# A change to a kernel

A Trainium2 kernel in raw Bass. Each change is traced through the code before it is run; then its result is given, and at the end why.

## The inputs

From the reference program:

~~~python
D_MODEL = 1024
BATCH = 1
SEQ = 512
DEPTH = 2
N_MIXERS = 2
N_RET = (DEPTH + 1) // 2
N_S5 = DEPTH // 2
RET_HEADS = 4
RET_DK = D_MODEL // RET_HEADS
RET_DV = 2 * RET_DK
RET_QK = RET_HEADS * RET_DK
RET_V = RET_HEADS * RET_DV
RET_PROJ = 2 * RET_QK + 2 * RET_V
RET_CHUNK = 128
ROPE_BASE = 10000.0
S5_GROUP = 16
S5_GROUPS = D_MODEL // S5_GROUP
S5_STATE = 64
DT_MIN = 1e-3
DT_MAX = 1e-1
D_FF = 2816
CONV_W = 3
EPS = 1e-6
GRID_W = 64
CTX_LEN = 256
N_FOURIER_GROUPS = 4
FOURIER_GROUP_DIM = D_MODEL // 8
FOURIER_WIDTH = N_FOURIER_GROUPS * FOURIER_GROUP_DIM
N_SGU_HEADS = 4
SGU_HEAD_DIM = D_MODEL // 8
SGU_WIDTH = N_SGU_HEADS * SGU_HEAD_DIM
CHUNK = 128
EVEN_IN_WIDTH = FOURIER_WIDTH + 2 * SGU_WIDTH
EVEN_OUT_WIDTH = FOURIER_WIDTH + SGU_WIDTH
NA_HEADS = 16
NA_HEAD_DIM = D_MODEL // NA_HEADS
WIN_H = 8
WIN_W = 16
N_MOD = 6
NEG_INF = -1e30
N_EVEN = (DEPTH + 1) // 2
N_ODD = DEPTH // 2
_drawn_inputs = setup_inputs
def setup_inputs(seed=0):
    out = dict(first_inputs(seed))
    for name, value in second_inputs(seed + 1).items():
        if name != "x":
            out[name + "_2"] = value
    return out
def setup_inputs(seed=0):
    import zlib
    import numpy as np
    out = dict(_drawn_inputs(seed))
    spreads = {}
    factors = {'s5_lam_re': 8.0,
     's5_c_im': 2.816,
     'ffn_conv_b': 5.138,
     'even_b_s_2': 3.402,
     'odd_q_g_2': 8.0,
     'odd_k_g_2': 8.0,
     'odd_rpb_2': 8.0,
     'ffn_conv_b_2': 8.0}
    for name, (base, spread) in spreads.items():
        noise = np.random.default_rng([zlib.crc32(name.encode()), seed]).standard_normal(out[name].shape)
        drawn = base * np.exp(spread * noise) if base else spread * noise
        out[name] = __import__('jax').numpy.asarray(drawn.astype(out[name].dtype))
    for name, factor in factors.items():
        out[name] = (out[name] * factor).astype(out[name].dtype)
    return out
~~~

## The kernel

This version passes the check below. Parts that the changes do not touch are left out, as marked.

~~~python
import math
from contextlib import ExitStack
import numpy as np
import concourse.bass as bass
from concourse import mybir
F = mybir.dt.float32
R = mybir.dt.float32r
I32 = mybir.dt.int32
ALU = mybir.AluOpType
ACT = mybir.ActivationFunctionType
AX = mybir.AxisListType.X
P = 128
L = 512
LC = 256
NF = 22
EPS = 1e-6
# ... lines 17 to 19 left out
for _name, _w in [("adab0", 48), ("adab1", 48), ("adab2", 48), ("adab3", 48),
                  ("n1g0", 8), ("n1g1", 8), ("n2g0", 8), ("n2g1", 8), ("fng", 8),
                  ("cw0", 66), ("cw1", 66), ("cw2", 66), ("cw3", 66),
                  ("cb0", 22), ("cb1", 22), ("cb2", 22), ("cb3", 22),
                  ("s5d", 8), ("qg", 1), ("kg", 1), ("lre", 32), ("lim", 32), ("ldt", 32)]:
    PV[_name] = _n
    _n += _w
NPV = _n
CC = {}
_n = 0
for _name, _w in [("one1024", 128), ("one512", 128), ("blk64", 128), ("ident", 128), ("ones", 128), ("invf", 1), ("eps", 1), ("halves", 1)]:
    CC[_name] = _n
    _n += _w
NCC = _n
W_FFN = {0: 64, 1: 154, 2: 240, 3: 338}
W_S5, W_GLU = 130, 138
W_EVEN, W_EVENV, W_EVENO = 220, 228, 232
W_Q, W_K, W_V, W_O = 306, 314, 322, 330
def w_ret(h):
    return 0 if h == 0 else 12 + 16 * (h - 1)
# ... lines 40 to 42 left out
    def __init__(self, handle, step=1):
        self.h = handle
        self.step = step
        self.n = 0
        self.at = {}
# ... lines 48 to 51 left out
    def up(self, *names):
        self.n += self.step
        for name in names:
            assert self.known or name not in self.at, name
            assert not self.known or self.at[name] == self.n, name
            self.at[name] = self.n
        return self.h, self.step
    def mark(self, name):
        self.at[name] = self.n
    def of(self, name):
        if not self.known:
            return self.h, self.at.get(name, 0)
        return self.h, self.at[name]
    def now(self):
        return self.h, self.n
class Nothing:
    def then_inc(self, h, k):
        return self
class Engine:
# ... lines 71 to 73 left out
    def wait_ge(self, h, v):
        if v > self.waited.get(id(h), 0):
            self.waited[id(h)] = v
            if self.e is not None:
                self.e.wait_ge(h, v)
    def matmul(self, *a, **k):
        return Nothing() if self.e is None else self.e.matmul(*a, **k)
    def transpose(self, *a, **k):
        return Nothing() if self.e is None else self.e.transpose(*a, **k)
    def activation(self, *a, **k):
        return Nothing() if self.e is None else self.e.activation(*a, **k)
    def tensor_tensor(self, *a, **k):
        return Nothing() if self.e is None else self.e.tensor_tensor(*a, **k)
# ... lines 87 to 90 left out
    def tensor_scalar(self, *a, **k):
        return Nothing() if self.e is None else self.e.tensor_scalar(*a, **k)
    def scalar_tensor_tensor(self, *a, **k):
        return Nothing() if self.e is None else self.e.scalar_tensor_tensor(*a, **k)
# ... lines 95 to 98 left out
    def reciprocal(self, *a, **k):
        return Nothing() if self.e is None else self.e.reciprocal(*a, **k)
    def memset(self, *a, **k):
        return Nothing() if self.e is None else self.e.memset(*a, **k)
    def dma_start(self, *a, **k):
        return Nothing() if self.e is None else self.e.dma_start(*a, **k)
class Space:
    pass
def build(nc, d):
    top = ExitStack()
    with top:
        sems = [0]
        def sem(name):
            sems[0] += 1
            return top.enter_context(nc.semaphore(f"{name}_{sems[0]}"))
        vec, act, pool, pe = (Done(sem(f"{n}_done")) for n in ("vec", "act", "pool", "pe"))
        every = [vec, act, pool, pe]
        def landing(name):
            every.append(Done(sem(f"{name}_landed"), 16))
            return every[-1]
        BK = [top.enter_context(nc.psum_tensor(f"bk{i}", [P, 512], F)) for i in range(8)]
        B0 = (nc.sbuf_base + 511) // 512 * 512
        END = nc.sbuf_usable_end
        def at(name, off, shape, dt=F):
            size = 4
            for n in shape[1:]:
                size *= n
            assert B0 + off + size <= END, (name, B0 + off + size - END)
            return nc.alloc_sbuf_tensor_at(name, list(shape), dt, offset=B0 + off)
        NR, NH, NA = 4, 3, 2
        X = at("X", 0, [P, 8, L])
        HH = at("HH", 16384, [P, 8, L], R)
        HL = at("HL", 32768, [P, 8, L], R)
        nst = at("nst", 49152, [P, 128])
        raw = [at(f"raw{i}", 49664 + 4096 * i, [P, 1024]) for i in range(NR)]
        wh = [at(f"wh{i}", 66048 + 4096 * i, [P, 1024], R) for i in range(NH)]
        wl = [at(f"wl{i}", 78336 + 4096 * i, [P, 1024], R) for i in range(NH)]
        MODREG = 90624
        ar = [at(f"ar{i}", MODREG + 4096 * i, [P, 1024]) for i in range(NA)]
# ... lines 138 to 152 stand in the diff
        cssq = at("cssq", CS + 4096, [P, LC])
        crs = at("crs", CS + 5120, [P, LC])
        Z = 141312
        def vec_of(name, i=0, n=1):
            return pv[:, PV[name] + i:PV[name] + i + n]
        def con(name):
            w = {"invf": 1, "eps": 1, "halves": 1}.get(name, 128)
            return cst[:, CC[name]:CC[name] + w]
        def mod(ms, part, j):
            return mods[:, ms, 8 * part + j:8 * part + j + 1]
        d_pv, d_cst = landing("pv"), landing("cst")
        d_x = [landing("x") for _ in range(2)]
# ... lines 165 to 171 stand in the diff
        def open_units(tag, w0, n):
            u0 = units.n
            units.n += n
            if not pe.known:
                base[tag] = u0
                plan.extend(range(w0, w0 + n))
            assert base[tag] == u0
            return u0
        def last_unit(tag, m, nk):
            return base[tag] + ((m + 1) * nk - 1) // 8
        bank = [None] * 8
# ... lines 183 to 188 left out
        def gemm(e, tag, w0, n_out, nk, xh, xl, xw, t, banks, frees, pair=False, hn=None, after_pair=lambda: None):
            u0 = open_units(tag, w0, (n_out * nk + 7) // 8)
            m0 = 0
            if pair and hn is not None:
                m0 = 2
                for which, k in AHEAD:
                    e.wait_ge(*(act.of(("hh", hn.tag, k)) if which == "high" else vec.of(("h", hn.tag, k))))
# ... lines 196 to 256 left out
        def gemm_tok(e, tag, w0, n_tt, xh, xl, xw, banks, frees):
            u0 = open_units(tag, w0, 4)
# ... lines 259 to 284 left out
        def run(g):
            for _ in g:
                pass
        split = Space()
        def hi(e, u):
            while split.hi <= min(u, len(plan) - 1):
                i = split.hi
                split.hi += 1
                e.wait_ge(*d_raw[i % NR].of(("w", i)))
                if i >= NH:
                    e.wait_ge(*pe.of(("unit", i - NH)))
                e.activation(wh[i % NH][:, :], raw[i % NR][:, :], ACT.Copy).then_inc(*act.up(("hi", i)))
        def lo(e, u, sums=True):
            while split.lo <= min(u, len(plan) - 1):
                i = split.lo
                split.lo += 1
                e.wait_ge(*d_raw[i % NR].of(("w", i)))
                e.wait_ge(*act.of(("hi", i)))
                if i >= NH:
                    e.wait_ge(*pe.of(("unit", i - NH)))
                e.tensor_tensor(wl[i % NH][:, :], raw[i % NR][:, :], wh[i % NH][:, :].bitcast(F), ALU.subtract).then_inc(*vec.up(("lo", i)))
                feed.append(("w", i))
                if sums:
                    mod_steps(e)
# ... lines 309 to 312 left out
        MODS = [(layer, f) for layer in range(4) for f in range(48)]
        mm_ = Space()
# ... lines 315 to 320 left out
        def mod_step(e):
# ... lines 322 to 324 left out
            mm_.n += 1
            layer, f = MODS[n]
            if layer < 2:
                sets = [(layer, 0)]
            elif layer == 2:
# ... lines 330 to 340 stand in the diff
                last.then_inc(*vec.up(("ttr", n, len(sets) - 1 - q)))
            feed.append(("a", n))
            if f % 8 == 7:
                part = f // 8
                for ms, c in sets:
                    dst = mods[:, ms, 8 * part:8 * part + 8]
                    e.wait_ge(*d_pv.of("pv"))
                    e.wait_ge(*vec.now())
                    add = e.tensor_tensor(dst, dst, vec_of(f"adab{layer}", 8 * part, 8), ALU.add)
                    if part in (1, 4):
                        add.then_inc(*vec.up())
                        e.wait_ge(*vec.now())
                        if layer < 2:
                            add = e.tensor_scalar(dst, dst, 1.0, None, ALU.add)
                        else:
                            gain = vec_of(("n1g" if part == 1 else "n2g") + str(layer - 2), 0, 8)
                            add = e.scalar_tensor_tensor(out=dst, in0=dst, scalar=1.0, in1=gain, op0=ALU.add, op1=ALU.mult)
                    add.then_inc(*vec.up(("mod", ms, part)))
        def need_mod(e, ms, part):
            layer = {0: 0, 1: 1, 2: 2, 4: 2, 3: 3, 5: 3}[ms]
            while mm_.n <= layer * 48 + 8 * part + 7:
                mod_step(e)
            e.wait_ge(*vec.of(("mod", ms, part)))
        st_ = Space()
        st_.n = 0
        def norm(tag, src, t, hh, hl, ms, parts, war, direct=False, columns=False, b=5, wide=False):
# ... lines 367 to 374 left out
            n.st = nst[:, st_.n:st_.n + n.nt]
            st_.n += n.nt
            return n
        def token_sums(e, b, src, w, start, stop, c0=0):
            for tt in range(src.shape[1] // 128):
# ... lines 380 to 385 stand in the diff
            return mm
        def norm_square(e, n, j, done, name):
            e.wait_ge(*done.of(name))
            dst = n.ssq if j == 0 and not n.direct else n.tm[j % 2]
            if j == 0:
                for other, before in n.war:
                    e.wait_ge(*other.of(before))
            elif n.direct:
                if j > 1:
                    e.wait_ge(*pe.of(("ss", n.tag, j - 2)))
            elif j > 2:
                e.wait_ge(*pool.of(("ss", n.tag, j - 2)))
            e.activation(dst[:, :n.t], n.src[:, j, :n.t], ACT.Square).then_inc(*act.up(("sq", n.tag, j)))
        def norm_add(e, n, j):
            e.wait_ge(*act.of(("sq", n.tag, j)))
            e.wait_ge(*pool.now())
            e.tensor_tensor(n.ssq[:, :n.t], n.ssq[:, :n.t], n.tm[j % 2][:, :n.t], ALU.add).then_inc(*pool.up(("ss", n.tag, j)))
        def busy(e, n, b=7):
            claim(e, b)
            for _ in range(n):
                e.matmul(BK[b][:, 0:128], con("ident"), cst[:, 0:128], start=True, stop=True)
            bank[b] = None
        def norm_sum(e, n, b, between=4):
# ... lines 409 to 420 stand in the diff
                return
            added = 6 if n.wide and n is not n_f0 else 5
            e.wait_ge(*pool.of(("ss", n.tag, added)))
            token_sums(e, b, n.ssq[:, :n.t], w, True, False)
            if n.wide:
                busy(e, between)
            for j in range(added + 1, 8):
                e.wait_ge(*act.of(("sq", n.tag, j)))
                mm = token_sums(e, b, n.tm[j % 2][:, :n.t], w, False, j == 7)
            mm.then_inc(*pe.up(("ms", n.tag)))
        def norm_turn(e, n, b, last=None):
            if n.wide:
                busy(e, 3)
            e.wait_ge(*vec.of(("rs", n.tag)))
            spread(e, b, n.st, n.nt).then_inc(*pe.up(("turned", n.tag)))
            assert n.b == b
            bank[b] = (vec, last or ("xs", n.tag, 7))
            if n.wide:
                busy(e, 7)
        def norm_root(e, n, b):
            e.wait_ge(*d_cst.of("cst"))
            e.wait_ge(*pe.of(("ms", n.tag)))
            e.activation(n.st, BK[b][:, :n.nt], ACT.Sqrt, bias=con("eps"), scale=1.0).then_inc(*act.up(("root", n.tag)))
        def norm_inverse(e, n):
            e.wait_ge(*act.of(("root", n.tag)))
            e.reciprocal(n.st, n.st).then_inc(*vec.up(("rs", n.tag)))
        def norm_scaled(e, n, j):
            e.wait_ge(*pe.of(("turned", n.tag)))
            e.wait_ge(*vec.of(("mod", n.ms, n.parts[1])))
            nx = len(n.xs)
            if j >= nx:
                e.wait_ge(*act.of(("hh", n.tag, j - nx)))
                e.wait_ge(*vec.of(("h", n.tag, j - nx)))
            e.scalar_tensor_tensor(out=n.xs[j % nx][:, :n.t], in0=n.src[:, j, :n.t], scalar=mod(n.ms, n.parts[1], j), in1=BK[n.b][:, :n.t],
                                   op0=ALU.mult, op1=ALU.mult).then_inc(*vec.up(("xs", n.tag, j)))
        def norm_high(e, n, j):
            e.wait_ge(*vec.of(("xs", n.tag, j)))
            e.wait_ge(*vec.of(("mod", n.ms, n.parts[0])))
            if n.columns:
                if j >= 2:
                    e.wait_ge(*vec.of(("h", n.tag, j - 2)))
                e.activation(n.pr[j % 2][:, :].rearrange("p (b r c) -> p b r c", b=8, c=8),
                             n.tm[j % 2][:, :].rearrange("p (r b c) -> p b r c", b=8, c=8),
                             ACT.Identity, bias=mod(n.ms, n.parts[0], j), scale=1.0).then_inc(*act.up(("pm", n.tag, j)))
                e.wait_ge(*act.now())
                e.activation(n.hh[:, j, :], n.pr[j % 2][:, :], ACT.Copy).then_inc(*act.up(("hh", n.tag, j)))
                return
            e.activation(n.hh[:, j, :n.t], n.xs[j % len(n.xs)][:, :n.t], ACT.Identity, bias=mod(n.ms, n.parts[0], j), scale=1.0).then_inc(*act.up(("hh", n.tag, j)))
        def norm_low(e, n, j):
            e.wait_ge(*act.of(("hh", n.tag, j)))
            if n.columns:
                e.tensor_tensor(n.hl[:, j, :], n.pr[j % 2][:, :], n.hh[:, j, :].bitcast(F), ALU.subtract).then_inc(*vec.up(("h", n.tag, j)))
                return
            e.scalar_tensor_tensor(out=n.hl[:, j, :n.t], in0=n.xs[j % len(n.xs)][:, :n.t], scalar=mod(n.ms, n.parts[0], j), in1=n.hh[:, j, :n.t].bitcast(F),
                                   op0=ALU.add, op1=ALU.subtract).then_inc(*vec.up(("h", n.tag, j)))
# ... lines 476 to 513 left out
        def trig_vec(e, tag, th, k):
# ... lines 515 to 531 left out
            e.tensor_scalar(k, k, -1.0, math.pi / 2, ALU.mult, ALU.add).then_inc(*vec.up(("quarter", tag)))
# ... lines 533 to 546 left out
        r.qk = at("qk", Z + 12288, [P, 4, L])
# ... lines 548 to 553 left out
        r.high = [r.oh, r.oh, r.oh, at("sgh", Z + 28672, [P, 4, L], R)]
        r.low = [r.ol, r.ol, r.ol, at("Ol", Z + 45056, [P, 4, L], R)]
        r.posi = at("posi", Z + 53248, [P, L], I32)
        r.th = at("th", Z + 55296, [P, L])
# ... lines 558 to 577 stand in the diff
                        behind_k()
                for q in gemm_tok(e, ("v", h), w_ret(h) + 4, 4, lambda k, tt: HH[:, k, tt * 128:tt * 128 + 128],
                                  lambda k, tt: HL[:, k, tt * 128:tt * 128 + 128], xw, VB, lambda tt: (act, ("vv", h, tt))):
# ... lines 581 to 584 left out
            def attend(h):
# ... lines 586 to 594 left out
                for j in range(4):
                    claim(e, GB[j])
                    e.wait_ge(*act.of(("vv", h, 3)))
                    for mt in range(4):
                        e.wait_ge(*vec.of(("st", h, mt)))
# ... lines 600 to 603 left out
            def mean(h):
                claim(e, 4)
                e.wait_ge(*pool.of(("osum", h, 3)))
                e.matmul(BK[4][:, :], con("one512"), ssq[:, :], start=True, stop=True).then_inc(*pe.up(("mean", h)))
                bank[4] = (vec, ("oc", h, 3))
            def var(h):
                claim(e, 5)
                e.wait_ge(*pool.of(("vsum", h, 3)))
                token_sums(e, 5, ssq, con("one512")[:, 0:1], True, True).then_inc(*pe.up(("var", h)))
                bank[5] = (act, ("oroot", h))
            def turned(h):
# ... lines 615 to 636 left out
            for m in out(2):
                if m == 0:
                    var(3)
                if m == 3:
                    turned(3)
# ... lines 642 to 656 stand in the diff
            def vv(h):
                for q in range(4):
                    hi(e, base[("v", h)] + q + 2)
                for tt in range(4):
# ... lines 661 to 663 left out
                    e.activation(r.vv[:, tt, :], BK[VB[tt]][:, :], ACT.Copy).then_inc(*act.up(("vv", h, tt)))
            def gate(h, beside=lambda m: None):
                if h == 1:
                    e.wait_ge(*d_c.of(("c", 2)))
                    for k in (1, 2):
                        e.activation(cB[k][:, :], cB[k][:, :], ACT.Silu).then_inc(*act.up(("c", k)))
                for m in range(4):
# ... lines 671 to 675 left out
                    e.activation(r.sg[:, m, :], BK[GB[m]][:, :], ACT.Silu).then_inc(*act.up(("sg", h, m)))
            def attend(h):
                for j in range(4):
# ... lines 679 to 683 left out
                    e.activation(r.O[:, j, :], BK[GB[j]][:, :], ACT.Copy).then_inc(*act.up(("O", h, j)))
# ... lines 685 to 694 left out
            def root(h):
                e.wait_ge(*pe.of(("var", h)))
                e.activation(ret_st(h), BK[5][:, 0:4], ACT.Sqrt, bias=con("eps"), scale=1.0).then_inc(*act.up(("oroot", h)))
            def high(h, j):
                e.wait_ge(*vec.of(("og", h, j)))
                if h in (1, 2):
                    e.wait_ge(*pe.of((("out", h - 1), 7)))
                e.activation(r.high[h][:, j, :], r.O[:, j, :], ACT.Copy).then_inc(*act.up(("oh", h, j)))
# ... lines 703 to 725 left out
            root(3)
            out(2, lambda m: high(3, m - 4) if m >= 4 else None)
            for m in range(8):
                hi(e, last_unit(("out", 3), m, 4) + 2)
# ... lines 730 to 748 stand in the diff
            e.tensor_scalar(r.th[:, :], r.th[:, :], con("invf"), None, ALU.mult).then_inc(*vec.up())
            trig_vec(e, "rope", r.th[:, :], r.k[:, :])
            def rotate(h, w):
                t1, t2 = BK[2 * w], BK[2 * w + 1]
                ra, rb = tm
                e.wait_ge(*act.of(("cos", "rope")))
                e.wait_ge(*pe.of((("qk", h, w), 1)))
# ... lines 756 to 761 left out
                e.tensor_tensor(r.qk[:, 2 * w, :], ra[:, :], rb[:, :], ALU.subtract).then_inc(*vec.up())
                e.wait_ge(*vec.now())
                e.tensor_tensor(ra[:, :], t1[:, :], r.sin[:, :], ALU.mult).then_inc(*vec.up())
                e.tensor_tensor(rb[:, :], t2[:, :], r.cos[:, :], ALU.mult).then_inc(*vec.up(("rotb", h, w)))
                e.wait_ge(*vec.now())
                e.tensor_tensor(r.qk[:, 2 * w + 1, :], ra[:, :], rb[:, :], ALU.add).then_inc(*vec.up(("rot", h, w)))
            def decayed(h):
                e.wait_ge(*d_dec.of("decay"))
                for mt in range(4):
# ... lines 771 to 774 left out
                    e.tensor_tensor(r.St[:, mt, :n], BK[4 + mt % 2][:, :n], r.D[:, h, :n], ALU.mult).then_inc(*vec.up(("st", h, mt)))
            def centred(h):
                e.wait_ge(*pe.of(("mean", h)))
                e.wait_ge(*act.of(("O", h, 3)))
                for j in range(4):
                    e.tensor_tensor(r.O[:, j, :], r.O[:, j, :], BK[4][:, :], ALU.subtract).then_inc(*vec.up(("oc", h, j)))
# ... lines 781 to 790 left out
            def low(h, j):
                e.wait_ge(*act.of(("oh", h, j)))
                e.tensor_tensor(r.low[h][:, j, :], r.O[:, j, :], r.high[h][:, j, :].bitcast(F), ALU.subtract).then_inc(*vec.up(("ol", h, j)))
# ... lines 794 to 839 left out
            end(vec, "ret")
        def ret_pool(e):
            e.dma_start(r.posi[:, :], d["pos"].partition_broadcast(P)).then_inc(*d_pos.up("pos"))
# ... lines 843 to 849 stand in the diff
                    e.tensor_tensor(ssq[:, :], r.O[:, 0, :] if j == 1 else ssq[:, :], r.O[:, j, :], ALU.add).then_inc(*pool.up(("osum", h, j)))
                for j in range(1, 4):
                    e.wait_ge(*act.of(("osq", h, j)))
                    e.wait_ge(*pool.now())
                    e.tensor_tensor(ssq[:, :], ssq[:, :], pr[j % 2][:, :], ALU.add).then_inc(*pool.up(("vsum", h, j)))
# ... lines 855 to 857 left out
        def ffn(tag, li, ms, x, t, hn, gh, gl, causal, nxt, prev, own=None):
# ... lines 859 to 878 left out
        def ffn_act(e, f, beside=lambda e, *key: None):
            for bi, (j0, n) in enumerate(f.blocks):
                for j in range(j0, j0 + n):
# ... lines 882 to 890 left out
                    e.activation(g[:, :f.t], BK[b][:, :f.t], ACT.Identity, bias=vec_of(f"cb{f.li}", j),
                                 scale=vec_of(f"cw{f.li}", (2 if f.causal else 1) * NF + j)).then_inc(*act.up(("id", f.tag, j)))
# ... lines 893 to 940 left out
                    e.tensor_tensor(p[:, :t], g[:, :t], BK[b + 1][:, :t], ALU.mult).then_inc(*vec.up(("pr", f.tag, j)))
# ... lines 942 to 952 left out
        E_d = nc.dram_tensor("E_d", (8, P, 1024), F, kind="Internal").ap()
        F_d = nc.dram_tensor("F_d", (P, 8, 1024), F, kind="Internal").ap()
        K_d = nc.dram_tensor("K_d", (16, 64, 240), F, kind="Internal").ap()
        M_d = nc.dram_tensor("M_d", (P, 64, 128), F, kind="Internal").ap()
# ... lines 957 to 971 left out
        s.S = at("S", T0 + 8192, [P, 32, 64])
# ... lines 973 to 977 left out
        def tables_vec(e, part):
            z = s.z
            lr, li = vec_of("lre", 0, 32), vec_of("lim", 0, 32)
            def step(op, *a):
                e.wait_ge(*vec.now())
                return op(*a)
# ... lines 984 to 997 left out
            def powers(n):
                ar = s.PW[:, 0, n, :].unsqueeze(1).to_broadcast([P, n, 32])
                ai = s.PW[:, 1, n, :].unsqueeze(1).to_broadcast([P, n, 32])
                u0, u1 = s.sp[:, 7:7 + n, :], s.sp[:, 11:11 + n, :]
# ... lines 1002 to 1014 left out
            def turn(q):
                double(s.tz[:, 0, q + 1, :], s.tz[:, 1, q + 1, :], s.tz[:, 0, q, :], s.tz[:, 1, q, :])
            ar, ai = s.PW[:, 0, 1, :], s.PW[:, 1, 1, :]
# ... lines 1018 to 1070 left out
        def piece_pe(e, bt):
# ... lines 1072 to 1083 left out
            for ri in range(2):
                for q in range(4):
                    for hf in range(2):
                        rows = slice(64 * hf, 64 * hf + 64)
# ... lines 1088 to 1106 left out
        def tables_pool(e):
# ... lines 1108 to 1119 left out
            u0, u1 = (s.stg[:, q, :].rearrange("p (a b) -> p a b", b=16) for q in range(2))
# ... lines 1121 to 1207 left out
        def s5_pe(e):
# ... lines 1209 to 1241 left out
            def out(qr):
                for i, bt in enumerate((2 * qr, 2 * qr + 1)):
# ... lines 1244 to 1246 left out
                    for q in range(4):
                        for ri, zz in ((0, s.zr), (1, s.zi)):
                            for hf in range(2):
                                rows = slice(64 * hf, 64 * hf + 64)
# ... lines 1251 to 1334 left out
        def s5_vec(e):
# ... lines 1336 to 1382 left out
            for m in range(8):
# ... lines 1384 to 1390 left out
                xs = X[:, m, :].rearrange("p (c s) -> p s c", s=8)
                e.tensor_tensor(xs, xs, g[:, :].rearrange("p (s c) -> p s c", s=8), ALU.add).then_inc(*vec.up(("x", "glu", m)))
            end(vec, "s5")
        def s5_pool(e):
# ... lines 1395 to 1400 left out
            for n, (kind, bt) in enumerate(LOADS):
# ... lines 1402 to 1406 left out
                if kind == "E":
                    for ri in range(2):
                        e.wait_ge(*d_e[ri].of(("e", 7, ri)))
                    src = E_d[bt]
                elif kind == "M":
                    e.wait_ge(*d_m.of(("m", 7)))
                    src = M_d[:, 8 * bt:8 * bt + 8, :].rearrange("p g n -> p (g n)")
# ... lines 1414 to 1476 left out
            def scaled(j):
                e.wait_ge(*pe.of(("turned", "e")))
                if j >= 4:
                    e.wait_ge(*act.of(("hh", "e", j - 4)))
                    e.wait_ge(*vec.of(("h", "e", j - 4)))
                e.scalar_tensor_tensor(out=n_e.xs[j % 4][:, :], in0=X[:, j, :], scalar=gains[:, j:j + 1], in1=BK[4][:, :],
                                       op0=ALU.mult, op1=ALU.mult).then_inc(*vec.up(("xs", "e", j)))
# ... lines 1484 to 1498 left out
        unit = at("unit", CS + 5120, [P, 128], R)
# ... lines 1500 to 1668 left out
        def even_vec(e, v, early=lambda e, m: None, beside=lambda e, m: None):
            tag, t, nt, hn, half = v.tag, v.t, v.nt, v.hn, v.half
# ... lines 1671 to 1682 left out
            def bias():
                e.wait_ge(*act.of("bias"))
                e.tensor_scalar(bsr[:, :], bsr[:, :], con("ident")[:, 1:2], None, ALU.mult).then_inc(*vec.up())
                e.wait_ge(*vec.now())
                e.scalar_tensor_tensor(out=bsM[:, :, :].rearrange("p g q -> p (g q)"), in0=bsh[:, :].bitcast(F), scalar=con("halves"), in1=bsr[:, :],
                                       op0=ALU.mult, op1=ALU.add).then_inc(*vec.up("bias"))
# ... lines 1689 to 1707 left out
            def low(k, src):
                e.wait_ge(*act.of(("mh", tag, k)))
                e.tensor_tensor(hn.hl[:, k, :t], src[:, :t], hn.hh[:, k, :t].bitcast(F), ALU.subtract).then_inc(*vec.up(("ml", tag, k)))
# ... lines 1711 to 1723 left out
            for tt in range(nt):
                sq = pr[tt % 2]
# ... lines 1726 to 1807 left out
        def odd_pe(e):
# ... lines 1809 to 1848 left out
            def scores(s_):
# ... lines 1850 to 1854 left out
                for part in range(2):
                    for hf in range(2):
                        rows = slice(64 * hf, 64 * hf + 64)
# ... lines 1858 to 1863 left out
            def turns(s_):
# ... lines 1865 to 1915 left out
        def odd_act(e):
            def root(i):
# ... lines 1918 to 1999 left out
        def odd_vec(e):
# ... lines 2001 to 2020 left out
            def scaled(n, limit):
                for i in range(r.done, min(n - 2, limit)):
                    key, m = QK[i]
                    dst = DST[key][:, m, :]
                    gain = o.nq[:, :] if key == "q" else vec_of("kg")
                    e.wait_ge(*pe.of(("qt", key, m)))
                    e.scalar_tensor_tensor(out=dst, in0=dst, scalar=gain, in1=BK[4 + i % 2][:, :WIDTH[key]],
                                           op0=ALU.mult, op1=ALU.mult).then_inc(*vec.up(("qk", key, m)))
                r.done = max(r.done, min(n - 2, limit))
# ... lines 2030 to 2124 left out
        def bias(e, h):
# ... lines 2126 to 2153 left out
        def tensor_program(e):
            e.wait_ge(*d_cst.of("cst"))
# ... lines 2156 to 2169 left out
            even_pe(e, v_c, lambda: norm_sum(e, n_f2, 6), early=lambda e, m: norm_turn(e, n_f2, 6) if m == 2 else None)
            ffn_pe(e, f2, lambda e, *key: norm_turn(e, n_cf2, 4) if key == ("up", 3) else None, lambda: norm_sum(e, n_cf2, 4))
            ffn_pe(e, fc, lambda e, *key: norm_turn(e, n_o, 5) if key == ("up", 3) else None, lambda: norm_sum(e, n_o, 5))
            odd_pe(e)
            norm_sum(e, n_f3, 5)
# ... lines 2175 to 2188 stand in the diff
                    tables_act(e, key[1])
                if key in PIECES:
                    piece_act(e, PIECES[key])
# ... lines 2192 to 2232 left out
        def gpsimd_program(e):
# ... lines 2234 to 2259 left out
            for j in range(1, 8):
                norm_add(e, n_o, j)
            end(pool, "f2")
# ... lines 2263 to 2276 stand in the diff
                if kind == "w" and i == 8:
                    for k in (1, 2):
                        e.dma_start(cB[k][:, :], d["cvec"][k].partition_broadcast(P)).then_inc(*d_c.up(("c", k)))
                if kind == "w" and i + NR < len(plan):
# ... lines 2281 to 2287 stand in the diff
                e.wait_ge(*vec.of(("x", ("f3", "dn", len(BLOCKS) - 1), m)))
                e.dma_start(d["out"][:, m, :], X[:, m, :]).then_inc(*d_out.up())
            e.wait_ge(*d_out.now())
            for done in (vec, act, pool, pe):
                e.wait_ge(*done.now())
        d_out = landing("out")
        def start_over():
# ... lines 2295 to 2301 stand in the diff
        scalar_program(Engine(None))
        gpsimd_program(Engine(None))
        sync_program(Engine(None))
# ... lines 2305 to 2310 left out
        def _(e):
            tensor_program(Engine(e))
        @block.vector
        def _(e):
            vector_program(Engine(e))
        @block.scalar
        def _(e):
            scalar_program(Engine(e))
        @block.gpsimd
        def _(e):
            gpsimd_program(Engine(e))
        @block.sync
        def _(e):
# ... lines 2324 to 2380 left out
    return np.ascontiguousarray(np.concatenate([w.T.reshape(48, 128, 1024) for w in ws]))
def _pv(i):
    dup = lambda v: np.concatenate([v, v]).reshape(128, 1)
    pair = lambda v: v.reshape(32, 128).T
    conv = lambda w: np.concatenate([_cols(w[k].reshape(-1)) for k in range(3)], axis=1)
    parts = {
# ... lines 2387 to 2393 left out
        "ldt": pair(np.repeat(i["s5_log_dt"][0][:, None], 64, axis=1)),
    }
    return np.ascontiguousarray(np.concatenate([parts[n] for n in PV], axis=1))
def _const():
    eye = np.eye(128)
    blk = np.kron(np.eye(2), np.ones((64, 64))) / 64
    invf = np.power(np.float32(10000.0), -(np.arange(128, dtype=np.float32) / np.float32(128)))
    c = {"one1024": np.full((128, 128), 1 / 1024), "one512": np.full((128, 128), 1 / 512), "blk64": blk, "ident": eye,
         "ones": np.ones((128, 128)), "invf": invf[:, None], "eps": np.full((128, 1), EPS),
         "halves": eye[:, 0:1] - eye[:, 1:2]}
    out = {"cst": np.concatenate([c[n] for n in CC], axis=1)}
    n = np.arange(512)[None, :] - np.arange(128)[:, None]
    lg = np.log1p(-np.exp2(-5.0 - np.arange(4)))
    out["decay"] = np.stack([np.where(n >= 0, np.exp(g * np.maximum(n, 0)), 0.0) / 16 for g in lg], axis=1)
    k = np.outer(np.arange(128), np.arange(128)) % 128
    out["dftc"] = np.concatenate([np.cos(2 * np.pi * k / 128), np.sin(2 * np.pi * k / 128)], axis=1) / 16
# ... lines 2410 to 2418 left out
    st = np.clip(qc - 8, 0, 48)
# ... lines 2420 to 2427 left out
def _arrays(i):
    a = dict(_const())
    a["x"] = i["x"][0].T.reshape(8, 128, L).transpose(1, 0, 2)
    a["ctx"] = i["ctx_2"][0].T.reshape(8, 128, LC).transpose(1, 0, 2)
    a["pos"] = i["pos"][0]
# ... lines 2433 to 2438 stand in the diff
            a["s5dd"][32 * q + n, :, :, n] = skip[:, q, :, n]
    a["wts"] = _weights(i)
    a["ada"] = _ada(i)
    a["wsT"] = i["even_w_s_2"][0].transpose(2, 0, 1)
    a["bs"] = np.zeros((128, 4, 128), np.float32)
    a["bs"][0] = a["bs"][1] = i["even_b_s_2"][0]
    pr = lambda w: w.reshape(32, 128, 16).transpose(1, 0, 2)
# ... lines 2446 to 2448 left out
    rows = [pad[:, 7 - qr:15 - qr, 15 - qc:63 - qc] for b in range(2) for qr in range(8) for qc in range(8 * b, 8 * b + 8)]
# ... lines 2450 to 2467 left out
~~~

## The check

Each version is built for the chip and then run in the instruction-level simulator with its race detector on. The run must end, and the outputs must be finite and agree with the reference within bounds. A version can fail by a data race, a semaphore race, a deadlock, NaN or inf, wrong values, a read of memory that it has not written, or a refusal by the build. The simulator fills memory that was never written with NaN and refuses most reads of bytes that still belong to an earlier tile. The race detector takes semaphore waits and drains, with what follows from them, as order. Queue order serves between TensorE's matmuls and transposes, except in the row-tile case below; on another engine it does not order a compute instruction's write after an earlier compute instruction's read, whatever the distance. It also counts as data races, when nothing orders them, two engines on one PSUM bank and 32-partition quadrant, reads included; two matmuls from different row tiles of one tiling mode into one bank and quadrant; and two Pool instructions in which different Q7 cores both read or both write the same 16 partitions, the cores being counted from each operand's start partition. A wait on an engine's compute instruction covers its earlier compute instructions. Most reads of SBUF or PSUM bytes last written under another tensor's name are refused, padding included.

## Change 1, to the kernel above

~~~diff
--- before.py
+++ after.py
@@ -138,15 +138,19 @@
         cB = [at(f"cB{i}", 98816 + 4096 * i, [P, 1024]) for i in range(3)]
         ttr = at("ttr", 111104, [P, 1024])
         NF0 = 16
-        first = [at(f"first{i}", 16384 + 4096 * i if i < 8 else 141312 + 12288 + 4096 * (i - 8), [P, 1024]) for i in range(NF0)]
+        first = [at(f"first{k}", MODREG if k == 0 else 102912 if k == 1 else 141312 + 12288 + 8192 * (k - 2) if k < 7 else 141312 + 59392, [P, 8, 256])
+                 for k in range(8)]
         pv = at("pv", 115200, [P, NPV])
         cst = at("cst", 118272, [P, NCC])
         mods = at("mods", 121344, [P, 6, 48])
-        A8 = at("A8", 121344 + 1152, [P, 3, 32])
         tm = [at(f"tm{i}", 122880 + 2048 * i, [P, L]) for i in range(2)]
         pr = [at(f"pr{i}", 126976 + 2048 * i, [P, L]) for i in range(2)]
         ssq = at("ssq", 131072, [P, L])
         rs = at("rs", 133120, [P, L])
+        half = [rs[:, 256 * i:256 * i + 256] for i in range(2)]
+        cc = at("cc", 121344 + 1152, [P, 8])
+        cw = at("cw", 98816, [P, 8, 32])
+        sel = at("sel", 141312 + 67584, [P, 516])
         CS = 135168
         ctm = [at(f"ctm{i}", CS + 1024 * i, [P, LC]) for i in range(2)]
         cpr = [at(f"cpr{i}", CS + 2048 + 1024 * i, [P, LC]) for i in range(2)]
@@ -165,7 +169,8 @@
         d_c = landing("c")
         d_raw = [landing("raw") for _ in range(NR)]
         d_ar = [landing("ada") for _ in range(NA)]
-        d_first = [landing("first") for _ in range(NF0)]
+        d_first = [landing("first") for _ in range(8)]
+        d_cc, d_sel = landing("cc"), landing("sel")
         plan, base = [], {}
         units = Space()
         units.n = 0
@@ -330,11 +335,11 @@
                 sets = [(2, 1), (4, 2)]
             else:
                 sets = [(3, 1), (5, 2)] if f < 16 else [(3, 1)]
-            tile, landed = (first[n], d_first[n]) if n < NF0 else (ar[n % NA], d_ar[n % NA])
+            tile, landed = ar[n % NA], d_ar[n % NA]
             e.wait_ge(*landed.of(("a", n)))
             for q, (ms, c) in enumerate(sets):
                 e.wait_ge(*act.of(("c", c)))
-                e.wait_ge(*vec.of(("ttr", n - 1, 0)) if n else vec.now())
+                e.wait_ge(*vec.of(("ttr", n - 1, 0)) if n > NF0 else vec.now())
                 if q:
                     e.wait_ge(*vec.now())
                 last = e.tensor_tensor_reduce(ttr[:, :], tile[:, :], cB[c][:, :], 1.0, 0.0, ALU.mult, ALU.add, mods[:, ms, f:f + 1])
@@ -380,6 +385,10 @@
                 mm = e.matmul(BK[b][:, c0 + tt:c0 + tt + 1], src[:, tt * 128:tt * 128 + 128], w, start=(start and tt == 0),
                               stop=(stop and tt == src.shape[1] // 128 - 1))
             return mm
+        def row_sums(e, b, src, start, stop):
+            for g in range(4):
+                mm = e.matmul(BK[b][32 * g:32 * g + 32, 0:128], con("one1024")[:, 0:32], src[:, g * 128:g * 128 + 128], start=start, stop=stop)
+            return mm
         def spread(e, b, col, n):
             for tt in range(n):
                 mm = e.transpose(BK[b][:, tt * 128:tt * 128 + 128], col[:, tt:tt + 1].to_broadcast([P, 128]), con("ident"))
@@ -409,12 +418,6 @@
             claim(e, b)
             bank[b] = (act, ("root", n.tag))
             w = con("one1024")[:, 0:1]
-            if n.direct:
-                for j in range(8):
-                    e.wait_ge(*act.of(("sq", n.tag, j)))
-                    mm = token_sums(e, b, n.tm[j % 2][:, :n.t], w, j == 0, j == 7)
-                    mm.then_inc(*pe.up(("ss", n.tag, j), *([("ms", n.tag)] if j == 7 else [])))
-                return
             if n in (n_ce, n_f2, n_cf2, n_o, n_co):
                 e.wait_ge(*pool.of(("ss", n.tag, 7)))
                 token_sums(e, b, n.ssq[:, :n.t], w, True, True).then_inc(*pe.up(("ms", n.tag)))
@@ -558,20 +561,141 @@
         r.k = at("k", Z + 57344, [P, L])
         d_dec, d_pos = landing("decay"), landing("pos")
         n_r = norm("r", X, L, HH, HL, 0, (0, 1), [], direct=True)
+        n_r.st = ssq[:, 0:128]
+        n_r.xs = tm + pr
         n_f0 = norm("f0", X, L, HH, HL, 0, (3, 4), [(pe, ("var", 2)), (vec, ("ol", 3, 3)), (vec, ("rot", 3, 1)), (pe, ("var", 3))], wide=True)
         VB, GB = [6, 7, 0, 1], [2, 3, 0, 1]
         def ret_st(h):
             return nst[:, 64 + 4 * h:68 + 4 * h]
+        def first_pe(e):
+            tag = ("qk", 0, 0)
+            u0 = open_units(tag, w_ret(0), 2)
+            def products(k):
+                e.wait_ge(*act.of("cw"))
+                e.wait_ge(*d_first[k].of(("k", k)))
+                if k > 1:
+                    e.wait_ge(*act.of(("half", k - 2)))
+                for q in range(8):
+                    g = q % 4
+                    mm = e.matmul(BK[6 + k % 2][32 * g:32 * g + 32, 0:256], cw[:, q, :], first[k][:, q, :], start=(q < 4), stop=(q > 3))
+                mm.then_inc(*pe.up(("half", k)))
+            def turn(k):
+                e.wait_ge(*act.of(("half", k)))
+                e.wait_ge(*d_sel.of("sel"))
+                if k > 1:
+                    e.wait_ge(*vec.of(("moved", k - 2)))
+                for q in range(2):
+                    mm = e.matmul(BK[2 + k % 2][:, q:q + 1], half[k % 2][:, 128 * q:128 * q + 128], sel[:, 512:513], start=True, stop=True)
+                mm.then_inc(*pe.up(("column", k)))
+            def step(k):
+                c = slice(k * 128, k * 128 + 128)
+                if k == 0:
+                    for m in range(2):
+                        e.wait_ge(*act.of(("hi", u0 + m)))
+                        e.wait_ge(*vec.of(("lo", u0 + m)))
+                e.wait_ge(*act.of(("hh", "r", k)))
+                for m in range(2):
+                    e.matmul(BK[m][:, :], wh[(u0 + m) % NH][:, c], HH[:, k, :], start=(k == 0), stop=False)
+                    e.matmul(BK[m][:, :], wl[(u0 + m) % NH][:, c], HH[:, k, :], start=False, stop=False)
+                e.wait_ge(*vec.of(("h", "r", k)))
+                for m in range(2):
+                    mm = e.matmul(BK[m][:, :], wh[(u0 + m) % NH][:, c], HL[:, k, :], start=False, stop=(k == 7))
+                    if k == 7:
+                        mm.then_inc(*pe.up(("unit", u0 + m), (tag, m)))
+                        bank[m] = (vec, ("rotb", 0, 0))
+            for j in range(8):
+                e.wait_ge(*act.of(("sq", "r", j)))
+                row_sums(e, 5, tm[j % 2], j == 0, j == 7).then_inc(*pe.up(("ss", "r", j), *([("ms", "r")] if j == 7 else [])))
+            products(0)
+            e.wait_ge(*d_sel.of("sel"))
+            e.wait_ge(*vec.of(("rs", "r")))
+            for g in range(4):
+                mm = e.matmul(BK[4][:, 128 * g:128 * g + 128], sel[:, 128 * g:128 * g + 128], n_r.st, start=True, stop=True)
+            mm.then_inc(*pe.up(("turned", "r")))
+            turn(0)
+            products(1)
+            turn(1)
+            step(0)
+            products(2)
+            turn(2)
+            for k in range(1, 8):
+                if k < 6:
+                    products(k + 2)
+                step(k)
+                if k < 6:
+                    turn(k + 2)
+            bank[2] = (vec, ("moved", 6))
+            bank[3] = (vec, ("moved", 7))
+            bank[4] = (vec, ("xs", "r", 7))
+            bank[5] = (act, ("root", "r"))
+            bank[6] = (act, ("half", 6))
+            bank[7] = (act, ("half", 7))
+        def first_act(e):
+            e.wait_ge(*d_cc.of("cc"))
+            e.activation(cw[:, :, :], cc[:, :].unsqueeze(2).to_broadcast([P, 8, 32]), ACT.Silu).then_inc(*act.up("cw"))
+            e.wait_ge(*d_cst.of("cst"))
+            e.activation(nst[:, 127:128], con("eps"), ACT.Sqrt).then_inc(*act.up())
+            for j in range(8):
+                norm_square(e, n_r, j, d_x[j // 4], "x")
+            hi(e, 0)
+            e.wait_ge(*pe.of(("ms", "r")))
+            e.activation(n_r.st, BK[5][:, 0:128], ACT.Sqrt, bias=con("eps"), scale=1.0).then_inc(*act.up(("root", "r")))
+            hi(e, 1)
+            def row(k):
+                e.wait_ge(*pe.of(("half", k)))
+                if k > 1:
+                    e.wait_ge(*pe.of(("column", k - 2)))
+                e.activation(half[k % 2], BK[6 + k % 2][:, 0:256], ACT.Copy).then_inc(*act.up(("half", k)))
+            def high(k):
+                e.wait_ge(*vec.of(("moved", k)))
+                e.wait_ge(*vec.of(("xs", "r", k)))
+                e.activation(HH[:, k, :], n_r.xs[k % 4][:, :], ACT.Identity, bias=mod(0, 0, k), scale=1.0).then_inc(*act.up(("hh", "r", k)))
+            row(0)
+            row(1)
+            for k in range(8):
+                if k == 6:
+                    hi(e, 2)
+                high(k)
+                if k < 6:
+                    row(k + 2)
+        def first_vec(e):
+            def moved(k):
+                e.wait_ge(*pe.of(("column", k)))
+                e.tensor_tensor(mods[:, 0, k:k + 9:8], BK[2 + k % 2][:, 0:2], vec_of("adab0", k, 9)[:, ::8], ALU.add).then_inc(
+                    *vec.up(("moved", k), *([("mod", 0, 0), ("mod", 0, 1)] if k == 7 else [])))
+            def scaled(k):
+                e.wait_ge(*pe.of(("turned", "r")))
+                if k > 3:
+                    e.wait_ge(*act.of(("hh", "r", k - 4)))
+                    e.wait_ge(*vec.of(("h", "r", k - 4)))
+                e.wait_ge(*vec.of(("moved", k)))
+                e.scalar_tensor_tensor(out=n_r.xs[k % 4][:, :], in0=X[:, k, :], scalar=mod(0, 1, k), in1=BK[4][:, :], op0=ALU.mult, op1=ALU.mult).then_inc(*vec.up(("xs", "r", k)))
+            def low(k):
+                e.wait_ge(*act.of(("hh", "r", k)))
+                e.scalar_tensor_tensor(out=HL[:, k, :], in0=n_r.xs[k % 4][:, :], scalar=mod(0, 0, k), in1=HH[:, k, :].bitcast(F),
+                                       op0=ALU.add, op1=ALU.subtract).then_inc(*vec.up(("h", "r", k)))
+            e.wait_ge(*d_pv.of("pv"))
+            gain = vec_of("adab0", 8, 8)
+            e.tensor_scalar(gain, gain, 1.0, None, ALU.add).then_inc(*vec.up())
+            e.wait_ge(*act.of(("root", "r")))
+            e.reciprocal(n_r.st, n_r.st).then_inc(*vec.up(("rs", "r")))
+            lo(e, 1)
+            for k in range(8):
+                moved(k)
+                scaled(k)
+                if k == 7:
+                    lo(e, 2)
+                low(k)
         def ret_pe(e):
-            norm_sum(e, n_r, 5)
-            norm_turn(e, n_r, 5)
+            first_pe(e)
             xw = h_of(n_r)
             hh = lambda k: HH[:, k, :]
             hl = lambda k: HL[:, k, :]
             def qkv(h, behind_q=None, behind_k=None, behind_v=None):
                 for w in range(2):
-                    run(gemm(e, ("qk", h, w), w_ret(h) + 2 * w, 2, 8, hh, hl, xw, L, [2 * w, 2 * w + 1],
-                             lambda m: (vec, ("rotb", h, w)), pair=(h == 0 and w == 0)))
+                    if h or w:
+                        run(gemm(e, ("qk", h, w), w_ret(h) + 2 * w, 2, 8, hh, hl, xw, L, [2 * w, 2 * w + 1],
+                                 lambda m: (vec, ("rotb", h, w))))
                     if w == 0 and behind_q:
                         behind_q()
                     if w == 1 and behind_k:
@@ -642,15 +766,11 @@
             run(out(3))
             end(pe, "ret")
         def ret_act(e):
-            for j in range(8):
-                norm_square(e, n_r, j, d_x[j // 4], "x")
-            hi(e, 1)
-            norm_root(e, n_r, 5)
-            hi(e, 2)
-            for j in range(8):
-                norm_high(e, n_r, j)
+            first_act(e)
             hi(e, 3)
             trig_act(e, "rope", r.th[:, :], r.k[:, :], r.sin[:, :], r.cos[:, :])
+            e.wait_ge(*d_c.of(("c", 0)))
+            e.activation(cB[0][:, :], cB[0][:, :], ACT.Silu).then_inc(*act.up(("c", 0)))
             def q_k(h):
                 for w in range(2):
                     hi(e, last_unit(("qk", h, w), 1, 8) + 2)
@@ -730,19 +850,7 @@
                 norm_square(e, n_f0, m, vec, ("x", ("out", 3), m))
             end(act, "ret")
         def ret_vec(e):
-            for _ in range(12):
-                mod_step(e)
-            lo(e, 1)
-            need_mod(e, 0, 0)
-            need_mod(e, 0, 1)
-            norm_inverse(e, n_r)
-            norm_scaled(e, n_r, 0)
-            for j in range(8):
-                if j < 7:
-                    norm_scaled(e, n_r, j + 1)
-                norm_low(e, n_r, j)
-                if j == 3:
-                    lo(e, 2)
+            first_vec(e)
             e.wait_ge(*d_pos.of("pos"))
             e.tensor_copy(r.th[:, :], r.posi[:, :]).then_inc(*vec.up())
             e.wait_ge(*vec.now())
@@ -843,7 +951,7 @@
             e.wait_ge(*vec.of(("mod", 0, 1)))
             e.dma_start(r.D[:, :, :], d["decay"]).then_inc(*d_dec.up("decay"))
             for h in range(4):
-                e.wait_ge(*pe.of(("var", h - 1) if h else ("ms", "r")))
+                e.wait_ge(*pe.of(("var", h - 1) if h else ("turned", "r")))
                 for j in range(1, 4):
                     e.wait_ge(*act.of(("O", h, j)))
                     e.wait_ge(*pool.now())
@@ -2175,14 +2283,12 @@
             norm_turn(e, n_f3, 5)
             ffn_pe(e, f3)
         def scalar_program(e):
-            for i in range(2):
-                e.dma_start(X[:, 4 * i:4 * i + 4, :], d["x"][:, 4 * i:4 * i + 4, :]).then_inc(*d_x[i].up("x"))
+            e.dma_start(cc[:, :], d["ccol"]).then_inc(*d_cc.up("cc"))
             e.dma_start(cst[:, :], d["cst"]).then_inc(*d_cst.up("cst"))
+            e.dma_start(sel[:, :], d["sel"]).then_inc(*d_sel.up("sel"))
             e.dma_start(pv[:, :], d["pv"]).then_inc(*d_pv.up("pv"))
-            e.wait_ge(*d_c.of(("c", 0)))
-            e.activation(cB[0][:, :], cB[0][:, :], ACT.Silu).then_inc(*act.up(("c", 0)))
+            ret_act(e)
             e.wait_ge(*d_pv.of("pv"))
-            ret_act(e)
             norm_act(e, n_f0, 5)
             def tables(e, *key):
                 if key in (("up", 0), ("up", 1)):
@@ -2263,14 +2369,16 @@
             end(pool, "cf2")
             odd_pool(e)
         def sync_program(e):
-            e.dma_start(cB[0][:, :], d["cvec"][0].partition_broadcast(P)).then_inc(*d_c.up(("c", 0)))
-            for i in range(NF0):
-                e.dma_start(first[i][:, :], d["ada"][i]).then_inc(*d_first[i].up(("a", i)))
-                if i in (7, 9):
-                    k = (i - 7) // 2
-                    e.dma_start(raw[k][:, :], d["wts"][plan[k]]).then_inc(*d_raw[k].up(("w", k)))
+            for i in range(2):
+                e.dma_start(X[:, 4 * i:4 * i + 4, :], d["x"][:, 4 * i:4 * i + 4, :]).then_inc(*d_x[i].up("x"))
+            for i in range(2):
+                e.dma_start(raw[i][:, :], d["wts"][plan[i]]).then_inc(*d_raw[i].up(("w", i)))
+            for k in range(8):
+                e.dma_start(first[k][:, :, :], d["adaK"][k]).then_inc(*d_first[k].up(("k", k)))
             for i in range(2, NR):
                 e.dma_start(raw[i][:, :], d["wts"][plan[i]]).then_inc(*d_raw[i].up(("w", i)))
+            e.wait_ge(*pe.of(("half", 7)))
+            e.dma_start(cB[0][:, :], d["cvec"][0].partition_broadcast(P)).then_inc(*d_c.up(("c", 0)))
             for i in range(NF0, NF0 + NA):
                 e.dma_start(ar[i % NA][:, :], d["ada"][i]).then_inc(*d_ar[i % NA].up(("a", i)))
             for kind, i in feed:
@@ -2281,7 +2389,7 @@
                     e.wait_ge(*act.of(("hi", i)))
                     e.wait_ge(*vec.of(("lo", i)))
                     e.dma_start(raw[i % NR][:, :], d["wts"][plan[i + NR]]).then_inc(*d_raw[i % NR].up(("w", i + NR)))
-                if kind == "a" and i >= NF0 and i + NA < len(MODS):
+                if kind == "a" and i + NA < len(MODS):
                     e.wait_ge(*vec.of(("ttr", i, 0)))
                     e.dma_start(ar[i % NA][:, :], d["ada"][i + NA]).then_inc(*d_ar[i % NA].up(("a", i + NA)))
             for m in range(8):
@@ -2295,7 +2403,7 @@
             units.n = 0
             bank[:] = [None] * 8
             split.hi = split.lo = 0
-            mm_.n = 0
+            mm_.n = NF0
         start_over()
         tensor_program(Engine(None))
         vector_program(Engine(None))
@@ -2433,6 +2541,12 @@
     a["pv"] = _pv(i)
     a["cvec"] = np.stack([i["c"][0], i["c_2"][0], i["c_ctx_2"]])
     skip = i["s5_d"][0].reshape(8, 4, 2, 16)
+    a["sel"] = np.zeros((128, 516), np.float32)
+    for g in range(4):
+        a["sel"][32 * g, 128 * g:128 * g + 128] = 1.0
+    a["sel"][::32, 512] = 1.0
+    a["ccol"] = i["c"][0].reshape(8, 128).T
+    a["adaK"] = i["ada_w"][0][:, :2048].reshape(8, 128, 2, 8, 128).transpose(3, 1, 0, 2, 4).reshape(8, 128, 8, 256)
     a["s5dd"] = np.zeros((128, 8, 2, 16), np.float32)
     for q in range(4):
         for n in range(16):
~~~

### Trace

1. Hunks in order.
- Layout: `first` becomes 8 tiles [P,8,256]. `half` aliases `rs`; `cc`, `cw`, `sel` are new; `A8` goes.
- Semaphores: 8 `d_first`, plus `d_cc` and `d_sel`.
- `mod_step`: tile always from `ar`, `vec.now()` up to n=16.
- `row_sums` is added and the direct branch of `norm_sum` removed.
- `n_r.st`, `n_r.xs`, `first_pe`, `first_act` and `first_vec` are added. `ret_pe`, `ret_act` and `ret_vec` call them. The pool wait becomes `("turned","r")`.
- DMAs are rearranged on scalar and sync, and `mm_.n = NF0`.
- Host arrays `sel`, `ccol`, `adaK` are added.

2. Layout in bytes.
- `first[0]` is 90624..98816, exactly ar0 and ar1. `cw` is 98816..99840, inside cB[0]. `first[1]` is 102912..111104, cB[1] and cB[2].
- `first[2..6]` run 153600..194560, ending where `r.posi` starts (Z+53248). `first[7]` is 200704..208896, starting where `r.k` ends.
- `sel` is 208896..210960. `vs` ends highest, at 212096, so against about 212,800 about 700 bytes remain for B0. `nc.sbuf_base` is not printed, so nothing shows an overflow.
- `cc` is 122496..122528, below tm at 122880.
- Does anything still name `A8`? No printed line does.

3. Host indices.
- `adaK` reshapes to (q,p,part,k,n) and transposes to (k,p,q,part,n). So `first[k][p,q,128*part+n]` is W[128q+p, 1024part+128k+n].
- `ccol[p,q]` is c[128q+p]. These match in the contraction.
- `sel[32g,128g:128g+128]=1`, and column 512 has ones at rows 0, 32, 64 and 96.

4. Sums of squares.
- `row_sums` writes BK[5][32g:32g+32, 0:128] from a 128x32 stationary. `start` at j=0 clears one quadrant per g, as the Trainium skill's PSUM page states, so the four groups in the bank do not disturb one another.
- All are K=128, so there is no second row tile. All 128 partitions are written before `Sqrt` reads `BK[5][:, 0:128]`.
- `turned` uses `sel` blocks as stationary: output[m,n] = st[32g,n], a correct broadcast to token 128g+n. Each `start` clears bits, not data, so the earlier columns of BK[4] survive.

5. Modulation.
- `products(k)`: q=0..3 start quadrants 0..3 and q=4..7 add to them. Bank is 6+k%2.
- `row(k)` copies 256 columns; `turn(k)` contracts with column 512 and sums the four quadrants into column `q` of BK[2+k%2].
- `mods[:, 0, k:k+9:8]` is k and k+8. `vec_of("adab0", k, 9)[:, ::8]` is also k and k+8; for k=7 that is 7 and 15.
- The +1 sits in adab0[8:16]. Is that bias read again? Layer 0 resumes at f=16, part 2, so no.
- Is the gain write visible to `moved(0)`? `moved(0)` waits on `column 0`, which PE issues after waiting for `("rs","r")`, itself after the gain increment. Ordered.

6. Buffer reuse.
- BK[6+k%2]: `products(k)` waits `half k-2`. `half[k%2]`: `row(k)` waits `column k-2`. BK[2+k%2]: `turn(k)` waits `moved k-2`.
- Squares alternate tm with a wait on `("ss","r",j-2)`, which the new `row_sums` increments. xs[k%4] at k=4 waits hh 0 and h 0; at k=0 vec waited `turned`, behind all PE reads of tm.
- Could `moved(k+1)` meet a read of column 8+k? `low(k)` waited hh k, and Act waited xs k, so it is ordered even if strides were widened to ranges.
- ssq: Pool waits `("turned","r")`, after PE reads st and after vec wrote it.

7. Progress of the three streams.
- PE: squares, products0, turned, turn0, products1, turn1, step0, products2, turn2, then k=1: products3, step1, turn3.
- Act: row0, row1, high0, row2, high1, row3. Vec: moved0, scaled0, low0, moved1 and on.
- step0 needs h 0, thus high0 and `moved 0`, thus column 0: earlier on PE. turn2 needs half 2; Act reaches row2 after high0. turn3 needs row3 after high1.
- Last: k=5 issues products7, step5, turn7. step6 and step7 need moved 6 and 7, whose columns are issued. `hi(e, 2)` waits for raw 2, sent without any wait. Weights 0 and 1 use wh[0] and wh[1], released at step7. This chain has no cycle.

8. Sync and DMA overlays.
- After `e.wait_ge(*pe.of(("half", 7)))` come cB[0], ar 16 and 17. All reads of `cw` and of every `first` tile precede half 7, so these overlays and the later cB[1], cB[2] are ordered.
- r.D waits ("mod",0,1), now set by `moved(7)`, after half 7. r.qk is written after `(tag,1)`, after products7.
- The rope tables wait on vec work behind moved 7.

9. `lo` calls `mod_steps(e)` when `sums` is true, and `first_vec` calls `lo(e, 1)` before `moved(0)`. Would a `mod_step(16)` run there? It would wait for `("a",16)`, which sync sends only after half 7, needing vec's own later work: a deadlock.
- The same holds at `lo(e, 2)`: act ("c",0) comes after `trig_act`, which needs vec's `quarter`.
- The body of `mod_steps` is left out, so whether it steps at units 0 to 2 is open. The old `need_mod` calls after `lo(e, 1)` do not settle it either. This stays a risk, not a finding.

10. Banks and names at hand-over.
- bank[2], bank[3] carry moved 6 and 7; bank[4] xs 7; bank[5] root; bank[6], bank[7] half 6 and 7; bank[0], bank[1] rotb.
- `("unit",0)`, `("unit",1)`, `("qk",0,0)` 0 and 1, `("hh","r",k)`, `("h","r",k)` are all marked once. ("mod",0,0) and ("mod",0,1) are marked at moved 7.
- mod_step(16) uses `vec.now()`, so no missing ttr 15.
- The dummy `nst[:, 127:128]` lies beyond `ret_st`, which ends at 79.
- In `first_act` no pv is read, and cst is waited for before `con("eps")`. Vec reads `invf` behind act root.

11. Operand legality: `cc` broadcast by step 0 on ScalarE is a plain access pattern. PSUM outputs start at 0/32/64/96. Each vec instruction takes one PSUM tensor. GpSimd touches none.

12. Weighing: no fault is shown by the printed lines. The riskiest new access is DMA of cB[0] and ar over `cw` and `first[0]`, closed by the wait on `("half", 7)`. The remaining doubt is deadlock through the unseen `mod_steps`, with the narrow space total behind it. The forecast is a pass.

Verdict before the run: it passes the check (chance of passing: 70 in 100).

### Result

The version passed the check. It also gave the right result on a Trainium2 chip.

## Why change 1 passed

A near version failed with a data race:

~~~text
PsumBankConflict: PSUM bank conflict (core 0): Activation READ(turns) and the earlier PE WRITE(turns) both use PSUM bank 6, partitions 0-31, and nothing orders them: the earlier instruction is PE instruction #43 and engine Activation is only synchronized with PE instructions through #40.
Prior Instruction I-246 :  PE Matmult out=[dt.float32@turns_set+1024:[[2048, 128], [1, 128]]] in=[dt.float32@ssq_84_set+32768:[[512, 32], [1, 128]], dt.float32@cst_78_set+49984:[[771, 32], [1, 128]]] start_tensor_calc=True stop_tensor_calc=True tile_size=(32, 128) tile_position=(64, 0)  update:S[pe_done_4]++1
[cut]
~~~

From that version to this one (the hunks that bear on the fault; 8 others are left out):

~~~diff
--- before.py
+++ after.py
@@ -579,10 +578,13 @@
                 for q in range(8):
                     g = q % 4
-                    mm = e.matmul(BK[6 + k % 2][32 * g:32 * g + 32, 128:384], cw[:, q, :], first[k][:, q, :], start=(q < 4), stop=(q > 3))
+                    mm = e.matmul(BK[6 + k % 2][32 * g:32 * g + 32, 0:256], cw[:, q, :], first[k][:, q, :], start=(q < 4), stop=(q > 3))
                 mm.then_inc(*pe.up(("half", k)))
             def turn(k):
                 e.wait_ge(*act.of(("half", k)))
+                e.wait_ge(*d_sel.of("sel"))
+                if k > 1:
+                    e.wait_ge(*vec.of(("moved", k - 2)))
                 for q in range(2):
-                    mm = e.matmul(BK[3][:, 2 * k + q:2 * k + q + 1], half[k % 2][:, 128 * q:128 * q + 128], con("sel")[:, 0:1], start=True, stop=True)
+                    mm = e.matmul(BK[2 + k % 2][:, q:q + 1], half[k % 2][:, 128 * q:128 * q + 128], sel[:, 512:513], start=True, stop=True)
                 mm.then_inc(*pe.up(("column", k)))
             def step(k):
@@ -606,9 +608,9 @@
                 row_sums(e, 5, tm[j % 2], j == 0, j == 7).then_inc(*pe.up(("ss", "r", j), *([("ms", "r")] if j == 7 else [])))
             products(0)
+            e.wait_ge(*d_sel.of("sel"))
             e.wait_ge(*vec.of(("rs", "r")))
             for g in range(4):
-                rows = slice(32 * g, 32 * g + 32)
-                e.matmul(BK[4 + g][:, 0:128], con("sel")[rows, :], n_r.st[rows, :], start=True, stop=True).then_inc(
-                    *pe.up(("turned", "r", g), *([("turned", "r")] if g == 3 else [])))
+                mm = e.matmul(BK[4][:, 128 * g:128 * g + 128], sel[:, 128 * g:128 * g + 128], n_r.st, start=True, stop=True)
+            mm.then_inc(*pe.up(("turned", "r")))
             turn(0)
             products(1)
@@ -641,5 +646,5 @@
                 if k > 1:
                     e.wait_ge(*pe.of(("column", k - 2)))
-                e.activation(half[k % 2], BK[6 + k % 2][:, 128:384], ACT.Copy).then_inc(*act.up(("half", k)))
+                e.activation(half[k % 2], BK[6 + k % 2][:, 0:256], ACT.Copy).then_inc(*act.up(("half", k)))
             def high(k):
                 e.wait_ge(*vec.of(("moved", k)))
@@ -657,5 +662,5 @@
             def moved(k):
                 e.wait_ge(*pe.of(("column", k)))
-                e.tensor_tensor(mods[:, 0, k:k + 9:8], BK[3][:, 2 * k:2 * k + 2], vec_of("adab0", k, 9)[:, ::8], ALU.add).then_inc(
+                e.tensor_tensor(mods[:, 0, k:k + 9:8], BK[2 + k % 2][:, 0:2], vec_of("adab0", k, 9)[:, ::8], ALU.add).then_inc(
                     *vec.up(("moved", k), *([("mod", 0, 0), ("mod", 0, 1)] if k == 7 else [])))
             def scaled(k):
@@ -665,6 +670,5 @@
                     e.wait_ge(*vec.of(("h", "r", k - 4)))
                 e.wait_ge(*vec.of(("moved", k)))
-                e.scalar_tensor_tensor(out=n_r.xs[k % 4][:, :].rearrange("p (g n) -> p g n", g=4), in0=X[:, k, :].rearrange("p (g n) -> p g n", g=4),
-                                       scalar=mod(0, 1, k), in1=turns[:, :, 0:128], op0=ALU.mult, op1=ALU.mult).then_inc(*vec.up(("xs", "r", k)))
+                e.scalar_tensor_tensor(out=n_r.xs[k % 4][:, :], in0=X[:, k, :], scalar=mod(0, 1, k), in1=BK[4][:, :], op0=ALU.mult, op1=ALU.mult).then_inc(*vec.up(("xs", "r", k)))
             def low(k):
                 e.wait_ge(*act.of(("hh", "r", k)))
@@ -2537,4 +2542,8 @@
     a["cvec"] = np.stack([i["c"][0], i["c_2"][0], i["c_ctx_2"]])
     skip = i["s5_d"][0].reshape(8, 4, 2, 16)
+    a["sel"] = np.zeros((128, 516), np.float32)
+    for g in range(4):
+        a["sel"][32 * g, 128 * g:128 * g + 128] = 1.0
+    a["sel"][::32, 512] = 1.0
     a["ccol"] = i["c"][0].reshape(8, 128).T
     a["adaK"] = i["ada_w"][0][:, :2048].reshape(8, 128, 2, 8, 128).transpose(3, 1, 0, 2, 4).reshape(8, 128, 8, 256)
~~~

The easiest place to break was the spread of the inverse root. PE issues it right after `products(0)`, while ScalarE may already be copying `half` out of bank 6.

In the near version it wrote `BK[4 + g][:, 0:128]`. The message's offset 1024 in `turns` is its third bank, bank 6, and `tile_position=(64, 0)` means g=2. Recounted, 8×4 `row_sums` matmuls plus 8 products make #40, and g=2 is #43. The reader is therefore `row(0)`, which waits only for `("half", 0)`. Columns 0:128 and 128:384 are disjoint, but the rule in the message and the Trainium skill's PSUM page is bank × quadrant, whatever the columns.

Here four full-height selectors write `BK[4][:, 128 * g:128 * g + 128]`, while `row` reads `BK[6 + k % 2]`. Only VectorE reads bank 4, after `("turned", "r")`. Each `start` clears bits, not data, so one bank can hold all four blocks.

A second near-version pair is likely but not reported: `turn(1)` writes `BK[3]` with no wait for `moved(0)`, which reads it. The passing version alternates `BK[2 + k % 2]` and waits for `("moved", k - 2)`.

The trace in hindsight. Step 4 places the spread in `BK[4]`, and step 6 closes banks 2, 3, 6 and 7 by their waits. No step sets the spread's write beside `row(0)`'s read, the pair that failed in the near version, so the decisive separation was only implied. Recounts agree: `sel` ends at 210960, and `first[7]` starts at 200704.

The pass settles the doubts left open: the unseen body of `mod_steps` in step 9 causes no deadlock at `lo(e, 1)` or `lo(e, 2)`, and the unprinted `nc.sbuf_base` in step 2 leaves enough room. The chip result was right as well.

To carry over. When a change places new matmul outputs between a product and its evacuation, list each engine's accesses by PSUM bank and 32-partition quadrant, and require a wait for each cross-engine pair even where the columns are disjoint.
